# A change to a kernel

A Trainium2 kernel in raw Bass. Each change is traced through the code before it is run; then its result is given, and at the end why.

## The inputs

From the reference program:

~~~python
D_MODEL = 1024
BATCH = 1
SEQ = 1024
DEPTH = 2
HEAD_DIM = 64
A_HEADS = D_MODEL // 4 // HEAD_DIM
A_WIDTH = A_HEADS * HEAD_DIM
B_HEADS = D_MODEL // 2 // (2 * HEAD_DIM)
B_QK = B_HEADS * 2 * HEAD_DIM
B_V = B_HEADS * 2 * HEAD_DIM
C_WIDTH = D_MODEL // 4
MIX_WIDTH = A_WIDTH + B_V + C_WIDTH
IN_COLS = 3 * A_WIDTH + 2 * B_QK + B_V + 3 * C_WIDTH
SPLITS = (A_WIDTH, 2 * A_WIDTH, 3 * A_WIDTH,
          3 * A_WIDTH + B_QK, 3 * A_WIDTH + 2 * B_QK, 3 * A_WIDTH + 2 * B_QK + B_V,
          3 * A_WIDTH + 2 * B_QK + B_V + C_WIDTH, 3 * A_WIDTH + 2 * B_QK + B_V + 2 * C_WIDTH)
DILATED_PATTERNS = ((128, 1), (512, 4), (2048, 16))
Q_BLOCK = 128
CONV_WIDTH = 3
D_FF = ((8 * D_MODEL // 3 + 127) // 128) * 128
ROPE_THETA = 500000.0
ROPE_FRACTION = 4
NORM_EPS = 1e-6
SUBLN_EPS = 1e-5
kernel_name = "hybrid_dilated_diffattn_shortconv_block"
_drawn_inputs = setup_inputs
def setup_inputs(seed: int = 0) -> dict:
    key = jax.random.key(seed)
    ks = jax.random.split(key, 16)
    def nrm(k, shape, scale):
        return jax.random.normal(k, shape, jnp.float32) * scale
    return {
        "x": nrm(ks[0], (BATCH, SEQ, D_MODEL), 1.0),
        "positions": jnp.tile(jnp.arange(SEQ, dtype=jnp.int32)[None, :], (BATCH, 1)),
        "norm_mix_g": 1.0 + nrm(ks[1], (DEPTH, D_MODEL), 0.05),
        "w_in": nrm(ks[2], (DEPTH, D_MODEL, IN_COLS), D_MODEL ** -0.5),
        "lambda_q1": nrm(ks[3], (DEPTH, HEAD_DIM), 0.1),
        "lambda_k1": nrm(ks[4], (DEPTH, HEAD_DIM), 0.1),
        "lambda_q2": nrm(ks[5], (DEPTH, HEAD_DIM), 0.1),
        "lambda_k2": nrm(ks[6], (DEPTH, HEAD_DIM), 0.1),
        "subln_g": 1.0 + nrm(ks[7], (DEPTH, 2 * HEAD_DIM), 0.05),
        "conv_mix_w": nrm(ks[8], (DEPTH, CONV_WIDTH, C_WIDTH), CONV_WIDTH ** -0.5),
        "w_out": nrm(ks[9], (DEPTH, MIX_WIDTH, D_MODEL), MIX_WIDTH ** -0.5),
        "norm_ffn_g": 1.0 + nrm(ks[10], (DEPTH, D_MODEL), 0.05),
        "w_up": nrm(ks[11], (DEPTH, D_MODEL, 2 * D_FF), D_MODEL ** -0.5),
        "conv_ffn_w": nrm(ks[12], (DEPTH, CONV_WIDTH, D_FF), CONV_WIDTH ** -0.5),
        "w_down": nrm(ks[13], (DEPTH, D_FF, D_MODEL), D_FF ** -0.5),
        "final_g": 1.0 + nrm(ks[14], (D_MODEL,), 0.05),
    }
def setup_inputs(seed=0):
    import zlib
    import numpy as np
    out = dict(_drawn_inputs(seed))
    spreads = {}
    factors = {}
    for name, (base, spread) in spreads.items():
        noise = np.random.default_rng([zlib.crc32(name.encode()), seed]).standard_normal(out[name].shape)
        drawn = base * np.exp(spread * noise) if base else spread * noise
        out[name] = __import__('jax').numpy.asarray(drawn.astype(out[name].dtype))
    for name, factor in factors.items():
        out[name] = (out[name] * factor).astype(out[name].dtype)
    return out
~~~

## The kernel

This version passes the check below. Parts that the changes do not touch are left out, as marked.

~~~python
import math
from contextlib import ExitStack
import numpy as np
import concourse.bass as bass
import concourse.mybir as mybir
P = 128
D_MODEL = 1024
SEQ = 1024
DEPTH = 2
HEAD_DIM = 64
A_UNITS = D_MODEL // 4 // P
B_UNITS = D_MODEL // 2 // P
# ... lines 13 to 15 left out
KT = D_MODEL // P
QB = SEQ // P
HALF = 512
TAPS = 3
# ... lines 20 to 25 stand in the diff
MIX_UNITS = A_UNITS + B_UNITS + C_UNITS
# ... lines 27 to 32 stand in the diff
V_CONV_MIX = 2 * KT
V_CONV_FFN = V_CONV_MIX + TAPS * C_UNITS
V_SUBLN = V_CONV_FFN + TAPS * F_TILES
# ... lines 36 to 38 left out
V_NEG_LAM = V_ONE_LESS + 1
V_SUBLN_SCALED = V_NEG_LAM + 1
NV = V_SUBLN_SCALED + 1
TWO_PI = 2 * math.pi
# ... lines 43 to 45 left out
ROUNDER = 1.5 * 2 ** 23
SIN_END = 3.1415925
class Seen:
# ... lines 49 to 52 left out
        return self.count[semaphore]
    def settle(self, engine):
        for semaphore, n in self.count.items():
# ... lines 56 to 62 stand in the diff
    with ctx:
        def sbuf(name, shape, dtype=f32):
            return ctx.enter_context(nc.sbuf_tensor(name, shape, dtype))
        def sem(name):
            return ctx.enter_context(nc.semaphore(name))
        h = sbuf("h", [P, KT, SEQ])
        x_hi = sbuf("x_hi", [P, KT, SEQ], f32r)
        x_lo = sbuf("x_lo", [P, KT, SEQ], f32r)
        stage = sbuf("stage", [P, W_SLOTS, D_MODEL])
        w_hi = sbuf("w_hi", [P, W_SLOTS, D_MODEL], f32r)
        w_lo = sbuf("w_lo", [P, W_SLOTS, D_MODEL], f32r)
        mix_hi = sbuf("mix_hi", [P, SEQ], f32r)
        mix_lo = sbuf("mix_lo", [P, SEQ], f32r)
        q_cur, k_cur = sbuf("q_cur", [P, SEQ]), sbuf("k_cur", [P, SEQ])
        v_cur = sbuf("v_cur", [P, QB, P])
        q_next, k_next = sbuf("q_next", [P, SEQ]), sbuf("k_next", [P, SEQ])
        v_next = sbuf("v_next", [P, SEQ])
        shuffled = sbuf("shuffled", [P, SEQ])
        prob = sbuf("prob", [P, 2, 2, SEQ])
        prob_t = sbuf("prob_t", [P, 2, HALF])
        heads = sbuf("heads", [P, QB, P])
        square = sbuf("square", [P, P])
        rstd_all = sbuf("rstd_all", [P, SEQ])
        padded = sbuf("padded", [P, TAPS - 1 + SEQ])
        cos_t, sin_t = sbuf("cos_t", [P, SEQ]), sbuf("sin_t", [P, SEQ])
        eye, ones = sbuf("eye", [P, P]), sbuf("ones", [P, P])
# ... lines 89 to 96 stand in the diff
        neg_top = sbuf("neg_top", [P, 2, 2])
        total, share = sbuf("total", [P, 2, 2]), sbuf("share", [P, 2, 2])
# ... lines 99 to 125 stand in the diff
        spread_done = sem("spread_done")
        rstd_ready = sem("rstd_ready")
        cur_ready = sem("cur_ready")
        next_ready, next_free = sem("next_ready"), sem("next_free")
        v_ready, v_turned = sem("v_ready"), sem("v_turned")
        v_kept = sem("v_kept")
        score_done, score_free = sem("score_done"), sem("score_free")
        top_ready, exp_done = sem("top_ready"), sem("exp_done")
        prob_ready, prob_free = sem("prob_ready"), sem("prob_free")
        turned_done, turned_out = sem("turned_done"), sem("turned_out")
        head_done, head_free = sem("head_done"), sem("head_free")
        head_sums_ready = sem("head_sums_ready")
        heads_ready = sem("heads_ready")
        heads_turned = sem("heads_turned")
# ... lines 140 to 146 stand in the diff
        block = ctx.enter_context(nc.Block())
# ... lines 148 to 157 stand in the diff
                    sp.wait_ge(stage_free, seen(stage_free))
                    sp.dma_start(stage[:, s, :], rounds[bass.ds(r, 1), s, :, :].rearrange("o p n -> (o p) n"))\
                      .then_inc(stage_full[s], 16)
                seen.settle(sp)
            for m in range(KT):
                sp.wait_ge(out_ready, m + 1)
                sp.dma_start(out_t[m * P:(m + 1) * P, :], h[:, m, :]).then_inc(out_done, 16)
            sp.wait_ge(out_done, 16 * KT)
        @block.gpsimd
        def _(pool):
            seen = Seen()
            pool.sem_inc(stage_free, W_SLOTS)
            with pool.Fori(0, TILES // W_SLOTS):
                for s in range(W_SLOTS):
                    pool.wait_ge(stage_full[s], seen(stage_full[s], 16))
                    pool.wait_ge(w_free, seen(w_free))
                    pool.tensor_copy(w_hi[:, s, :], stage[:, s, :]).then_inc(pool_seq, 1)
# ... lines 175 to 178 left out
                    pool.sem_inc(w_ready, 1)
                    pool.sem_inc(stage_free, 1)
                seen.settle(pool)
        @block.tensor
        def _(pe):
            seen = Seen()
            slot = [0]
            def next_slot():
                s = slot[0]
                slot[0] = (s + 1) % W_SLOTS
                return s
            def three_pass(out, slices, moving, start, stop):
                (s, w), (hi, lo) = slices, moving
# ... lines 192 to 219 stand in the diff
                        t = slice(n * HALF, (n + 1) * HALF)
                        begun, ended = three_pass(bank(DOWN + 2 * (m % pairs) + n), (s, slice(m * P, (m + 1) * P)),
                                                  (mix_hi[:, t], mix_lo[:, t]), True, True)
# ... lines 223 to 248 stand in the diff
                pe.wait_ge(score_free, seen(score_free))
                keys = (i + 1) * P
                rows = slice(HEAD_DIM * j, HEAD_DIM * (j + 1))
                for n in range(0, keys, HALF):
                    wide = min(HALF, keys - n)
                    last = pe.matmul(ps[:, SCORE + 2 * j + n // HALF, 0:wide], q_cur[rows, i * P:(i + 1) * P],
                                     k_cur[rows, n:n + wide], start=True, stop=True)
                last.then_inc(score_done, 1)
            def turn(source, blocks):
                for b in range(blocks):
                    last = pe.transpose(ps[:, TURNED, b * P:(b + 1) * P], source[:, b * P:(b + 1) * P], eye[:, :])
                last.then_inc(turned_done, 1)
# ... lines 261 to 266 left out
            def end_attend(i, dilated):
                todo = groups(i, dilated)
                pe.wait_ge(head_free, seen(head_free))
                for n, (j, b0, blocks) in enumerate(todo):
# ... lines 271 to 276 left out
                    for b in range(b0, b0 + blocks):
                        dims = slice(HEAD_DIM * j, HEAD_DIM * (j + 1)) if dilated else slice(0, P)
                        last = pe.matmul(ps[:, HEAD, dims], prob_t[:, n % 2, (b - b0) * P:(b - b0 + 1) * P],
                                         v_cur[:, b, dims], start=b == 0, stop=b == i)
                last.then_inc(head_done, 1)
            def turn_v():
                pe.wait_ge(v_ready, seen(v_ready))
                for b in range(QB):
                    last = pe.transpose(ps[:, TURNED + b // 4, (b % 4) * P:(b % 4 + 1) * P],
                                        v_next[:, b * P:(b + 1) * P], eye[:, :])
                last.then_inc(v_turned, 1)
            def turn_heads():
                pe.wait_ge(heads_ready, seen(heads_ready))
                for b in range(QB):
                    last = pe.transpose(ps[:, SCORE + b // 4, (b % 4) * P:(b % 4 + 1) * P], heads[:, b, :], eye[:, :])
                last.then_inc(heads_turned, 1)
            def unit(dilated):
                for i in range(QB):
# ... lines 295 to 305 left out
                    if i:
                        end_attend(i - 1, dilated)
                start_attend(QB - 1, dilated)
                end_attend(QB - 1, dilated)
                s = next_slot()
                project_half(s, 0)
# ... lines 312 to 325 stand in the diff
                    unit(True)
                    seen.settle(pe)
                with pe.Fori(0, B_UNITS - 1):
# ... lines 329 to 331 left out
                for _ in range(3):
                    project()
                down()
                down(last=True)
# ... lines 336 to 342 stand in the diff
                    for _ in range(2):
                        project()
                        project()
                        down()
# ... lines 347 to 366 stand in the diff
            def keep_turned(out):
                act.wait_ge(turned_done, seen(turned_done))
                act.activation(out, ps[:, TURNED, 0:out.shape[-1]], ACT.Copy).then_inc(turned_out, 1)
            def keep_v():
                act.wait_ge(v_turned, seen(v_turned))
                act.activation(v_cur[:, :, :].rearrange("p b d -> p (b d)"), bank(TURNED, 2), ACT.Copy)\
                   .then_inc(v_kept, 1)
            def keep_next():
                for new, cur in ((q_next, q_cur), (k_next, k_cur)):
                    act.wait_ge(next_ready, seen(next_ready))
                    act.activation(cur[:, :], new[:, :], ACT.Copy).then_inc(act_seq, 1)
                    act.wait_ge(act_seq, seen(act_seq))
                act.sem_inc(cur_ready, 1)
                act.sem_inc(next_free, 1)
            def keep_head(i, dilated):
                act.wait_ge(head_done, seen(head_done))
                if dilated:
                    for j in range(2):
                        dims = slice(HEAD_DIM * j, HEAD_DIM * (j + 1))
                        act.activation(heads[:, i, dims], ps[:, HEAD, dims], ACT.Copy, scale=share[:, i % 2, j:j + 1])\
                           .then_inc(act_seq, 1)
                        act.wait_ge(act_seq, seen(act_seq))
                else:
                    act.activation(heads[:, i, :], ps[:, HEAD, 0:P], ACT.Copy).then_inc(act_seq, 1)
                    act.wait_ge(act_seq, seen(act_seq))
                    act.activation(square[:, :], ps[:, HEAD, 0:P], ACT.Square, accum_out=head_sums[:, i:i + 1])\
                       .then_inc(act_seq, 1)
                    act.wait_ge(act_seq, seen(act_seq))
                act.sem_inc(head_free, 1)
# ... lines 396 to 401 left out
            def keep_hi(source):
                act.wait_ge(value_ready, seen(value_ready))
                act.activation(mix_hi[:, :], source, ACT.Copy).then_inc(hi_ready, 1)
            def unit(dilated, next_attends=True):
# ... lines 406 to 408 left out
                for i in range(QB):
                    sizes = [min(4, i + 1 - b) for _ in range(2 if dilated else 1) for b in range(0, i + 1, 4)]
                    for n in range(max(2, len(sizes))):
                        if n < len(sizes):
                            keep_turned(prob_t[:, n % 2, 0:sizes[n] * P])
                        if n < 2 and i + 1 < QB:
                            exps(i + 1, 1 - n, dilated)
                    act.wait_ge(turned_done, seen.count[turned_done]).then_inc(prob_free, 1)
                    keep_head(i, dilated)
                act.sem_inc(heads_ready if dilated else head_sums_ready, 1)
# ... lines 419 to 426 stand in the diff
            def hidden(f):
                conv_center(k_next[:, :], taps[:, TAPS * (f % 2) + 2:TAPS * (f % 2) + 3])
                act.wait_ge(conv_ready, seen(conv_ready))
# ... lines 430 to 443 stand in the diff
            with act.Fori(0, DEPTH):
                keep_rstd()
                keep_next()
# ... lines 447 to 451 left out
                    unit(False)
                    seen.settle(act)
                unit(False, next_attends=False)
# ... lines 455 to 462 stand in the diff
                seen.settle(act)
                with act.Fori(0, (F_TILES - 2) // 2):
# ... lines 465 to 489 stand in the diff
                   .then_inc(dve_seq, 1)
# ... lines 491 to 502 stand in the diff
                dve.wait_ge(dve_seq, seen(dve_seq))
                dve.tensor_scalar(y.bitcast(i32), mean.bitcast(i32), 1, None, ALU.arith_shift_right)\
                   .then_inc(dve_seq, 1)
                dve.wait_ge(dve_seq, seen(dve_seq))
                dve.tensor_scalar(y.bitcast(i32), y.bitcast(i32), -1.0, float(0x5F3759DF), ALU.mult, ALU.add)\
                   .then_inc(dve_seq, 1)
                dve.wait_ge(dve_seq, seen(dve_seq))
                for _ in range(3):
                    dve.scalar_tensor_tensor(t, y, -0.5, y, ALU.mult, ALU.mult).then_inc(dve_seq, 1)
                    dve.wait_ge(dve_seq, seen(dve_seq))
                    dve.tensor_tensor(t, t, mean, ALU.mult).then_inc(dve_seq, 1)
                    dve.wait_ge(dve_seq, seen(dve_seq))
                    dve.scalar_tensor_tensor(y, t, 1.5, y, ALU.add, ALU.mult).then_inc(dve_seq, 1)
                    dve.wait_ge(dve_seq, seen(dve_seq))
                return y
            def start_norm():
# ... lines 519 to 524 left out
                dve.sem_inc(diag_ready, 1)
                dve.wait_ge(rstd_ready, seen(rstd_ready))
            def rotate(x):
                swap = [p ^ (ROPE_DIMS // 2) for p in range(32)]
                dve.stream_shuffle(shuffled[:, :], x[:, :], swap).then_inc(dve_seq, 1)
                dve.wait_ge(dve_seq, seen(dve_seq))
                dve.tensor_tensor(shuffled[:, :], shuffled[:, :], sin_t[:, :], ALU.mult).then_inc(dve_seq, 1)
                dve.wait_ge(dve_seq, seen(dve_seq))
                dve.tensor_tensor(x[:, :], x[:, :], cos_t[:, :], ALU.mult).then_inc(dve_seq, 1)
                dve.wait_ge(dve_seq, seen(dve_seq))
                dve.tensor_tensor(x[:, :], x[:, :], shuffled[:, :], ALU.add).then_inc(dve_seq, 1)
                dve.wait_ge(dve_seq, seen(dve_seq))
                dve.sem_inc(next_ready, 1)
            def tops(i, dilated):
# ... lines 539 to 541 left out
                for j in (1, 0):
# ... lines 543 to 548 left out
                    dve.sem_inc(top_ready, 1)
                    if i < QB - 1:
                        dve.sem_inc(score_free, 1)
            def weigh(i):
                keys, at = (i + 1) * P, i % 2
                for j in (1, 0):
# ... lines 555 to 563 left out
                    dve.sem_inc(prob_ready, 1)
            def subtract(i):
# ... lines 566 to 575 left out
                dve.scalar_tensor_tensor(p0, p0, share[:, at, 0:1], p1, ALU.mult, ALU.add).then_inc(dve_seq, 1)
                dve.wait_ge(dve_seq, seen(dve_seq))
                dve.sem_inc(prob_ready, 1)
            def keep_lo(source, gain=1.0):
                dve.wait_ge(hi_ready, seen(hi_ready))
                dve.scalar_tensor_tensor(mix_lo[:, :], source, gain, mix_hi[:, :].bitcast(f32),
                                         ALU.mult, ALU.subtract).then_inc(dve_seq, 1)
                dve.wait_ge(dve_seq, seen(dve_seq))
                dve.sem_inc(mix_ready, 1)
            def unit(dilated, next_attends=True):
# ... lines 586 to 598 left out
                if not dilated:
# ... lines 600 to 605 left out
                    dve.sem_inc(heads_ready, 1)
# ... lines 607 to 614 left out
                if next_attends:
                    dve.sem_inc(v_ready, 1)
                    dve.sem_inc(score_free, 2)
            def conv_taps(out, tap):
                dve.wait_ge(gate_used, seen(gate_used))
                for back in (1, 2):
# ... lines 621 to 634 stand in the diff
                dve.wait_ge(silu_done, seen(silu_done))
                dve.tensor_tensor(k_next[:, :], k_next[:, :], q_next[:, :], ALU.mult).then_inc(dve_seq, 1)
                dve.wait_ge(dve_seq, seen(dve_seq))
                dve.sem_inc(value_ready, 1)
                keep_lo(k_next[:, :])
            dve.memset(ones[:, :], 1.0).then_inc(dve_seq, 1)
            dve.wait_ge(dve_seq, seen(dve_seq))
            dve.memset(padded[:, 0:TAPS - 1], 0.0).then_inc(dve_seq, 1)
            dve.wait_ge(dve_seq, seen(dve_seq))
# ... lines 644 to 690 stand in the diff
                dve.tensor_tensor(vec[:, layer, c], lam_exp[:, 2 * layer + 1:2 * layer + 2],
                                  lam_exp[:, 2 * layer:2 * layer + 1], ALU.subtract).then_inc(dve_seq, 1)
                dve.wait_ge(dve_seq, seen(dve_seq))
                dve.tensor_tensor(vec[:, layer, c], vec[:, layer, c],
                                  vec[:, layer, V_LAM_INIT:V_LAM_INIT + 1], ALU.subtract).then_inc(dve_seq, 1)
                dve.wait_ge(dve_seq, seen(dve_seq))
                dve.tensor_tensor(vec[:, layer, V_SUBLN_SCALED:V_SUBLN_SCALED + 1],
                                  vec[:, layer, V_SUBLN:V_SUBLN + 1],
                                  vec[:, layer, V_ONE_LESS:V_ONE_LESS + 1], ALU.mult).then_inc(dve_seq, 1)
# ... lines 700 to 713 stand in the diff
                seen.settle(dve)
                with dve.Fori(0, A_UNITS):
# ... lines 716 to 723 left out
                def gate(c, x):
                    dve.tensor_tensor(padded[:, TAPS - 1:], c[:, :], x[:, :], ALU.mult).then_inc(dve_seq, 1)
                    dve.wait_ge(dve_seq, seen(dve_seq))
                    dve.sem_inc(gate_ready, 1)
                def convolve(u, b, c):
                    conv_taps(c, lambda j: lay[:, V_CONV_MIX + TAPS * u + j:V_CONV_MIX + TAPS * u + j + 1])
                    dve.tensor_tensor(heads_flat, b[:, :], c[:, :], ALU.mult).then_inc(dve_seq, 1)
# ... lines 731 to 734 left out
                dve.sem_inc(value_ready, 1)
                evacuate(1, second[0])
                keep_lo(heads_flat)
                for out in second[1:]:
                    for n in range(2):
                        evacuate(n, out)
                gate(second[1], second[2])
                convolve(1, second[0], second[1])
                for m in range(KT):
                    add_down(m)
# ... lines 745 to 756 stand in the diff
                    load_taps(pair * (2 * TAPS) + V_CONV_FFN, 2)
                    hidden(0)
                    hidden(1)
                    seen.settle(dve)
                add_last_down(V_NEXT_G)
# ... lines 762 to 768 stand in the diff
def by_feature(a):
    return np.reshape(a, (-1, P)).T
def weight_stream(w_in, w_out, w_up, w_down):
    def projection(w, c):
        return w[:, c:c + P].reshape(KT, P, P).transpose(1, 0, 2).reshape(P, KT * P)
# ... lines 774 to 780 left out
    for layer in range(DEPTH):
# ... lines 782 to 796 left out
def kernel(x, positions, norm_mix_g, w_in, lambda_q1, lambda_k1, lambda_q2, lambda_k2, subln_g, conv_mix_w,
# ... lines 798 to 803 left out
        np.asarray(a) for a in (x, positions, norm_mix_g, w_in, lambda_q1, lambda_k1, lambda_q2, lambda_k2,
                                subln_g, conv_mix_w, w_out, norm_ffn_g, w_up, conv_ffn_w, w_down, final_g))
    vectors = np.zeros((P, DEPTH, NV), np.float32)
    for layer in range(DEPTH):
        v = vectors[:, layer]
        v[:, V_FFN_G:V_FFN_G + KT] = by_feature(norm_ffn_g[layer])
        v[:, V_NEXT_G:V_NEXT_G + KT] = by_feature(norm_mix_g[layer + 1] if layer + 1 < DEPTH else final_g)
        for j in range(TAPS):
            v[:, V_CONV_MIX + j:V_CONV_FFN:TAPS] = by_feature(conv_mix_w[layer, j])
            v[:, V_CONV_FFN + j:V_SUBLN:TAPS] = by_feature(conv_ffn_w[layer, j])
        v[:, V_SUBLN] = subln_g[layer]
        for n, a in enumerate((lambda_q1, lambda_k1, lambda_q2, lambda_k2)):
# ... lines 816 to 834 stand in the diff
    nc = bacc.Bacc("TRN2", target_bir_lowering=False, num_devices=1)
    ins = [nc.dram_tensor(n, a.shape, mybir.dt.from_np(a.dtype), kind="ExternalInput").ap() for n, a in arrays.items()]
    out = nc.dram_tensor("out_t", (D_MODEL, SEQ), mybir.dt.float32, kind="ExternalOutput").ap()
    build(nc, *ins, out)
    result = run_bass_kernel_spmd(nc, [arrays], core_ids=[0])
    return np.ascontiguousarray(result.results[0]["out_t"].T)[None]
~~~

## The check

Each version is built for the chip and then run in the instruction-level simulator with its race detector on. The run must end, and the outputs must be finite and agree with the reference within bounds. A version can fail by a data race, a semaphore race, a deadlock, NaN or inf, wrong values, a read of memory that it has not written, or a refusal by the build. The simulator fills memory that was never written with NaN and refuses most reads of bytes that still belong to an earlier tile. The race detector takes semaphore waits and drains, with what follows from them, as order. Queue order serves between TensorE's matmuls and transposes, except in the row-tile case below; on another engine it does not order a compute instruction's write after an earlier compute instruction's read, whatever the distance. It also counts as data races, when nothing orders them, two engines on one PSUM bank and 32-partition quadrant, reads included; two matmuls from different row tiles of one tiling mode into one bank and quadrant; and two Pool instructions in which different Q7 cores both read or both write the same 16 partitions, the cores being counted from each operand's start partition. A wait on an engine's compute instruction covers its earlier compute instructions. Most reads of SBUF or PSUM bytes last written under another tensor's name are refused, padding included.

## Change 1, to the kernel above

~~~diff
--- before.py
+++ after.py
@@ -20,6 +20,9 @@
 DILATED = ((128, 1), (512, 4), (2048, 16))
 ROPE_DIMS = HEAD_DIM // 4
 ROPE_THETA = 500000.0
+ROPE_PAIRS = ROPE_DIMS // 2
+CHUNKS = P // ROPE_PAIRS
+CHUNK = SEQ // CHUNKS
 NORM_EPS, SUBLN_EPS = 1e-6, 1e-5
 SCALE = HEAD_DIM ** -0.5
 NEG = -1e30
@@ -27,6 +30,7 @@
 LAYER_TILES = 4 * MIX_UNITS + 3 * F_TILES
 TILES = DEPTH * LAYER_TILES
 W_SLOTS = 2
+SQUARES_BEHIND = 3
 DOWN_PAIRS = 3
 FILLED = 4
 V_FFN_G, V_NEXT_G = 0, KT
@@ -56,7 +60,7 @@
             if n:
                 engine.wait_ge(semaphore, n).then_inc(semaphore, -n)
                 self.count[semaphore] = 0
-def build(nc, x_t, positions, stream, vectors, first_g, columns, identity, masks, out_t):
+def build(nc, x_t, positions, stream, vectors, first_g, frequency, identity, masks, out_t):
     f32, f32r, bf16, i32 = (mybir.dt.float32, mybir.dt.float32r, mybir.dt.bfloat16, mybir.dt.int32)
     ALU, ACT = mybir.AluOpType, mybir.ActivationFunctionType
     ctx = ExitStack()
@@ -89,8 +93,8 @@
         mask = sbuf("mask", [P, 3, SEQ], bf16)
         vec = sbuf("vec", [P, DEPTH, NV])
         lay = sbuf("lay", [P, NV])
-        g0 = sbuf("g0", [P, KT])
-        col = sbuf("col", [P, 2])
+        gain = sbuf("gain", [P, KT])
+        freq = sbuf("freq", [P, 1])
         taps = sbuf("taps", [P, 2 * TAPS])
         lam = sbuf("lam", [P, 2 * DEPTH])
         lam_exp = sbuf("lam_exp", [P, 2 * DEPTH])
@@ -99,27 +103,32 @@
         head_sums = sbuf("head_sums", [P, QB])
         rs = sbuf("rs", [P, 4, QB])
         ps = ctx.enter_context(nc.psum_tensor("ps", [P, 8, HALF], f32))
-        turns, angle = q_next, k_next
-        squares = (q_cur, k_cur)
+        squares = (q_cur[:, :], k_cur[:, :], prob[:, 0, 1, :], prob[:, 1, 1, :])
         diagonal = prob[:, 0, 0, :]
         heads_flat = heads[:, :, :].rearrange("p b d -> p (b d)")
+        place, angle, turns, minus_sin, plus_sin, cosine = (
+            heads_flat[:, n * CHUNK:(n + 1) * CHUNK] for n in range(6))
         def bank(b, n=1):
             return ps[:, b:b + n, :].rearrange("p b t -> p (b t)")
         PROJ, SCORE, TURNED, HEAD = 0, 2, 6, 7
         DOWN = SCORE
+        SPARE = SCORE + 2
         stage_full = [sem(f"stage_full{s}") for s in range(W_SLOTS)]
         stage_free = sem("stage_free")
         w_ready, w_free = sem("w_ready"), sem("w_free")
         pool_seq = sem("pool_seq")
-        consts_in, pos_in = sem("consts_in"), sem("pos_in")
+        vectors_in, gain_in = sem("vectors_in"), sem("gain_in")
+        eye_in, masks_in = sem("eye_in"), sem("masks_in")
+        pos_in, tables_in = sem("pos_in"), sem("tables_in")
         x_in = [sem(f"x_in{m}") for m in range(KT)]
-        consts_pe = sem("consts_pe")
+        lam_ready = sem("lam_ready")
         dve_seq, act_seq = sem("dve_seq"), sem("act_seq")
-        x_ready = sem("x_ready")
+        x_lo_ready = sem("x_lo_ready")
         half_done, half_free = sem("half_done"), sem("half_free")
         down_done, down_free = sem("down_done"), sem("down_free")
         mix_ready = sem("mix_ready")
-        h_new, x_hi_ready = sem("h_new"), sem("x_hi_ready")
+        h_new = sem("h_new")
+        x_hi_ready, x_hi_kept = sem("x_hi_ready"), sem("x_hi_kept")
         squares_ready, squares_used = sem("squares_ready"), sem("squares_used")
         sum_done = sem("sum_done")
         diag_ready = sem("diag_ready")
@@ -140,7 +149,7 @@
         value_ready, hi_ready = sem("value_ready"), sem("hi_ready")
         gate_ready, gate_used = sem("gate_ready"), sem("gate_used")
         conv_ready, silu_done = sem("conv_ready"), sem("silu_done")
-        angle_ready, trig_done = sem("angle_ready"), sem("trig_done")
+        angle_ready, tables_free = sem("angle_ready"), sem("tables_free")
         lam_summed = sem("lam_summed")
         lam_exped = sem("lam_exped")
         out_ready, out_done = sem("out_ready"), sem("out_done")
@@ -148,10 +157,7 @@
         @block.sync
         def _(sp):
             seen = Seen()
-            for source, tile in ((vectors, vec[:, :, :].rearrange("p l v -> p (l v)")), (first_g, g0[:, :]),
-                                 (columns, col[:, :]), (identity, eye[:, :]),
-                                 (masks, mask[:, :, :].rearrange("p m t -> p (m t)"))):
-                sp.dma_start(tile, source).then_inc(consts_in, 16)
+            sp.dma_start(vec[:, :, :].rearrange("p l v -> p (l v)"), vectors).then_inc(vectors_in, 16)
             rounds = stream.rearrange("(r s) p n -> r s p n", s=W_SLOTS)
             with sp.Fori(0, TILES // W_SLOTS) as r:
                 for s in range(W_SLOTS):
@@ -192,28 +198,28 @@
                 first = pe.matmul(out, w_hi[:, s, w], hi, start=start, stop=False)
                 pe.matmul(out, w_hi[:, s, w], lo, start=False, stop=False)
                 return first, pe.matmul(out, w_lo[:, s, w], hi, start=False, stop=stop)
-            def project_half(s, n, first=False):
+            def project_half(s, n):
                 t = slice(n * HALF, (n + 1) * HALF)
                 if n == 0:
                     pe.wait_ge(w_ready, seen(w_ready))
                 pe.wait_ge(half_free, seen(half_free))
                 for k in range(KT):
-                    if first and n == 0:
-                        pe.wait_ge(x_ready, seen(x_ready))
                     begun, last = three_pass(bank(PROJ + n), (s, slice(k * P, (k + 1) * P)),
                                              (x_hi[:, k, t], x_lo[:, k, t]), k == 0, k == KT - 1)
                     if n == 0 and k == 0:
                         begun.then_inc(w_free, 1)
                 last.then_inc(half_done, 1)
-            def project(first=False):
+            def project():
                 s = next_slot()
                 for n in range(2):
-                    project_half(s, n, first)
+                    project_half(s, n)
             def down(last=False):
                 pairs = 2 if last else DOWN_PAIRS
                 s = next_slot()
                 pe.wait_ge(w_ready, seen(w_ready))
                 pe.wait_ge(mix_ready, seen(mix_ready))
+                if last:
+                    pe.wait_ge(down_free, seen(down_free))
                 for m in range(KT):
                     pe.wait_ge(down_free, seen(down_free))
                     for n in range(2):
@@ -223,26 +229,58 @@
                         if m == 0 and n == 0:
                             begun.then_inc(w_free, 1)
                     ended.then_inc(down_done, 1)
-                    if last and m:
-                        sum_squares(m - 1)
+                    if last and m >= SQUARES_BEHIND:
+                        sum_squares(m - SQUARES_BEHIND)
                 if last:
-                    sum_squares(KT - 1)
+                    pe.sem_inc(down_free, 1)
             def sum_squares(m):
                 pe.wait_ge(squares_ready, seen(squares_ready))
                 for b in range(QB):
-                    last = pe.matmul(ps[:, HEAD, b:b + 1], squares[m % 2][:, b * P:(b + 1) * P], ones[:, 0:1],
+                    last = pe.matmul(ps[:, HEAD, b:b + 1], squares[m % 4][:, b * P:(b + 1) * P], ones[:, 0:1],
                                      start=m == 0 and b == 0, stop=m == KT - 1, skip_group_check=True)
                 if m == KT - 1:
                     last.then_inc(sum_done, 1)
-                elif m < KT - 2:
+                elif m < KT - 4:
                     last.then_inc(squares_used, 1)
-            def start_normed():
-                project(first=True)
+            def spread():
                 pe.wait_ge(diag_ready, seen(diag_ready))
                 for n in range(2):
                     last = pe.matmul(bank(SCORE + n), ones[:, :], diagonal[:, n * HALF:(n + 1) * HALF],
                                      start=True, stop=True)
                 last.then_inc(spread_done, 1)
+            def start_normed():
+                slots = (next_slot(), next_slot())
+                banks = (PROJ, SPARE)
+                pe.wait_ge(half_free, seen(half_free, 2))
+                for s, first_bank in zip(slots, banks):
+                    pe.wait_ge(w_ready, seen(w_ready))
+                    for k in range(KT):
+                        w = slice(k * P, (k + 1) * P)
+                        if s == slots[0]:
+                            pe.wait_ge(x_hi_ready, seen(x_hi_ready))
+                        for n in range(2):
+                            t = slice(n * HALF, (n + 1) * HALF)
+                            begun = pe.matmul(bank(first_bank + n), w_hi[:, s, w], x_hi[:, k, t],
+                                              start=k == 0, stop=False)
+                            if s == slots[0] and k == 0 and n == 0:
+                                begun.then_inc(w_free, 1)
+                            pe.matmul(bank(first_bank + n), w_lo[:, s, w], x_hi[:, k, t], start=False, stop=False)
+                        if s == slots[0] and 1 <= k <= SQUARES_BEHIND:
+                            sum_squares(KT - SQUARES_BEHIND + k - 1)
+                for s, first_bank in zip(slots, banks):
+                    for k in range(KT):
+                        w = slice(k * P, (k + 1) * P)
+                        if s == slots[0]:
+                            pe.wait_ge(x_lo_ready, seen(x_lo_ready))
+                        for n in range(2):
+                            last = pe.matmul(bank(first_bank + n), w_hi[:, s, w], x_lo[:, k, n * HALF:(n + 1) * HALF],
+                                             start=False, stop=k == KT - 1)
+                            if k == KT - 1:
+                                last.then_inc(half_done, 1)
+                            elif s == slots[1] and k == 0 and n == 0:
+                                last.then_inc(w_free, 1)
+                    if s == slots[0]:
+                        spread()
             def scores(i, j):
                 if i == 0 and j == 1:
                     pe.wait_ge(cur_ready, seen(cur_ready))
@@ -312,14 +350,14 @@
                 turn_heads()
                 project_half(s, 1)
                 down()
-            pe.wait_ge(consts_pe, seen(consts_pe))
+            pe.wait_ge(lam_ready, seen(lam_ready))
             pe.matmul(ps[:, TURNED, 0:2 * DEPTH], ones[:, :], lam[:, :], start=True, stop=True).then_inc(lam_summed, 1)
-            for m in range(KT):
+            for m in range(KT - SQUARES_BEHIND):
                 sum_squares(m)
+            pe.wait_ge(eye_in, 16)
             seen.settle(pe)
             with pe.Fori(0, DEPTH):
                 start_normed()
-                project()
                 project()
                 seen.settle(pe)
                 with pe.Fori(0, A_UNITS):
@@ -336,7 +374,6 @@
                 start_normed()
                 project()
                 project()
-                project()
                 down()
                 seen.settle(pe)
                 with pe.Fori(0, (F_TILES - 2) // 2):
@@ -347,20 +384,32 @@
                     seen.settle(pe)
                 down(last=True)
                 seen.settle(pe)
-            pe.wait_ge(diag_ready, seen(diag_ready))
-            for n in range(2):
-                last = pe.matmul(bank(SCORE + n), ones[:, :], diagonal[:, n * HALF:(n + 1) * HALF],
-                                 start=True, stop=True)
-            last.then_inc(spread_done, 1)
+            for m in range(KT - SQUARES_BEHIND, KT):
+                sum_squares(m)
+            spread()
         @block.scalar
         def _(act):
             seen = Seen()
-            def prepare(m, g):
-                act.wait_ge(h_new, seen(h_new))
-                act.activation(x_hi[:, m, :], h[:, m, :], ACT.Copy, scale=g).then_inc(x_hi_ready, 1)
-                if m >= 2:
+            def square_tile(m, loaded):
+                if loaded:
+                    act.wait_ge(x_in[m], 16)
+                else:
+                    act.wait_ge(h_new, seen(h_new))
+                if m >= 4:
                     act.wait_ge(squares_used, seen(squares_used))
-                act.activation(squares[m % 2][:, :], h[:, m, :], ACT.Square).then_inc(squares_ready, 1)
+                act.activation(squares[m % 4], h[:, m, :], ACT.Square).then_inc(squares_ready, 1)
+            def head_tile(m):
+                act.activation(x_hi[:, m, :], h[:, m, :], ACT.Copy, scale=gain[:, m:m + 1]).then_inc(act_seq, 1)
+                act.wait_ge(act_seq, seen(act_seq))
+                act.sem_inc(x_hi_ready, 1)
+                act.sem_inc(x_hi_kept, 1)
+            def prepare(loaded=False):
+                for m in range(KT):
+                    square_tile(m, loaded)
+                    if SQUARES_BEHIND + 1 <= m < KT - 1:
+                        head_tile(m - SQUARES_BEHIND - 1)
+                for m in range(KT - SQUARES_BEHIND - 2, KT):
+                    head_tile(m)
             def keep_rstd():
                 act.wait_ge(spread_done, seen(spread_done))
                 act.activation(rstd_all[:, :], bank(SCORE, 2), ACT.Copy).then_inc(rstd_ready, 1)
@@ -419,8 +468,8 @@
                 if next_attends:
                     keep_next()
                 act.wait_ge(heads_turned, seen(heads_turned))
-                gain = 1.0 if dilated else lay[:, V_SUBLN_SCALED:V_SUBLN_SCALED + 1]
-                act.activation(mix_hi[:, :], bank(SCORE, 2), ACT.Copy, scale=gain).then_inc(hi_ready, 1)
+                head_gain = 1.0 if dilated else lay[:, V_SUBLN_SCALED:V_SUBLN_SCALED + 1]
+                act.activation(mix_hi[:, :], bank(SCORE, 2), ACT.Copy, scale=head_gain).then_inc(hi_ready, 1)
             def conv_center(out, tap):
                 act.wait_ge(gate_ready, seen(gate_ready))
                 act.activation(out, padded[:, TAPS - 1:], ACT.Copy, scale=tap).then_inc(gate_used, 1)
@@ -430,14 +479,24 @@
                 act.activation(k_next[:, :], k_next[:, :], ACT.Silu).then_inc(silu_done, 1)
                 keep_hi(k_next[:, :])
             act.sem_inc(head_free, 1)
-            act.dma_start(v_next[:, :].bitcast(i32), positions).then_inc(pos_in, 16)
+            act.dma_start(place.bitcast(i32), positions).then_inc(pos_in, 16)
+            act.dma_start(freq[:, :], frequency).then_inc(pos_in, 16)
+            act.dma_start(gain[:, :], first_g).then_inc(gain_in, 16)
             for m in range(KT):
                 act.dma_start(h[:, m, :], x_t[m * P:(m + 1) * P, :]).then_inc(x_in[m], 16)
-            for m in range(KT):
-                prepare(m, g0[:, m:m + 1])
-            for wave, out in ((angle, sin_t), (turns, cos_t)):
-                act.wait_ge(angle_ready, seen(angle_ready))
-                act.activation(out[:, :], wave[:, :], ACT.Sin).then_inc(trig_done, 1)
+            act.dma_start(eye[:, :], identity).then_inc(eye_in, 16)
+            act.dma_start(mask[:, :, :].rearrange("p m t -> p (m t)"), masks).then_inc(masks_in, 16)
+            act.wait_ge(angle_ready, seen(angle_ready))
+            for wave, out in ((turns, minus_sin), (angle, plus_sin), (place, cosine)):
+                act.activation(out, wave, ACT.Sin).then_inc(act_seq, 1)
+            act.wait_ge(act_seq, seen(act_seq, 3))
+            act.wait_ge(tables_free, 1)
+            for head in (0, HEAD_DIM):
+                for row, table, source in ((head, sin_t, minus_sin), (head + ROPE_PAIRS, sin_t, plus_sin),
+                                           (head, cos_t, cosine), (head + ROPE_PAIRS, cos_t, cosine)):
+                    act.dma_start(table[row:row + ROPE_PAIRS, :], source).then_inc(tables_in, 16)
+            act.wait_ge(gain_in, 16)
+            prepare(loaded=True)
             act.wait_ge(lam_summed, seen(lam_summed))
             act.activation(lam_exp[:, :], ps[:, TURNED, 0:2 * DEPTH], ACT.Exp).then_inc(lam_exped, 1)
             seen.settle(act)
@@ -455,8 +514,7 @@
                 for u, out in enumerate((k_next[:, :], k_cur[:, :])):
                     conv_center(out, lay[:, V_CONV_MIX + TAPS * u + 2:V_CONV_MIX + TAPS * u + 3])
                     keep_hi(heads_flat)
-                for m in range(KT):
-                    prepare(m, lay[:, V_FFN_G + m:V_FFN_G + m + 1])
+                prepare()
                 keep_rstd()
                 hidden(0)
                 hidden(1)
@@ -465,25 +523,26 @@
                     hidden(0)
                     hidden(1)
                     seen.settle(act)
-                for m in range(KT):
-                    prepare(m, lay[:, V_NEXT_G + m:V_NEXT_G + m + 1])
+                prepare()
                 seen.settle(act)
             keep_rstd()
         @block.vector
         def _(dve):
             seen = Seen()
-            def evacuate(n, out):
+            def evacuate(n, out, first_bank=PROJ):
                 t = slice(n * HALF, (n + 1) * HALF)
                 dve.wait_ge(half_done, seen(half_done))
-                dve.tensor_tensor(out[:, t], bank(PROJ + n), rstd_all[:, t], ALU.mult).then_inc(dve_seq, 1)
-                dve.wait_ge(dve_seq, seen(dve_seq))
-                dve.sem_inc(half_free, 1)
-            def absorb(m, g):
-                dve.wait_ge(x_hi_ready, seen(x_hi_ready))
-                dve.scalar_tensor_tensor(x_lo[:, m, :], h[:, m, :], g, x_hi[:, m, :].bitcast(f32),
-                                         ALU.mult, ALU.subtract).then_inc(dve_seq, 1)
-                dve.wait_ge(dve_seq, seen(dve_seq))
-                dve.sem_inc(x_ready, 1)
+                dve.tensor_tensor(out[:, t], bank(first_bank + n), rstd_all[:, t], ALU.mult).then_inc(dve_seq, 1)
+                dve.wait_ge(dve_seq, seen(dve_seq))
+                if first_bank == PROJ:
+                    dve.sem_inc(half_free, 1)
+            def absorb():
+                for m in range(KT):
+                    dve.wait_ge(x_hi_kept, seen(x_hi_kept))
+                    dve.scalar_tensor_tensor(x_lo[:, m, :], h[:, m, :], gain[:, m:m + 1], x_hi[:, m, :].bitcast(f32),
+                                             ALU.mult, ALU.subtract).then_inc(dve_seq, 1)
+                    dve.wait_ge(dve_seq, seen(dve_seq))
+                    dve.sem_inc(x_lo_ready, 1)
             def add_down(m, pairs=DOWN_PAIRS):
                 dve.wait_ge(down_done, seen(down_done))
                 dve.tensor_tensor(h[:, m, :], bank(DOWN + 2 * (m % pairs), 2), h[:, m, :], ALU.add)\
@@ -491,12 +550,11 @@
                 dve.wait_ge(dve_seq, seen(dve_seq))
                 dve.sem_inc(down_free, 1)
             def add_last_down(g):
+                dve.tensor_copy(gain[:, :], lay[:, g:g + KT]).then_inc(dve_seq, 1)
+                dve.wait_ge(dve_seq, seen(dve_seq))
                 for m in range(KT):
                     add_down(m, 2)
                     dve.sem_inc(h_new, 1)
-                    if m:
-                        absorb(m - 1, lay[:, g + m - 1:g + m])
-                absorb(KT - 1, lay[:, g + KT - 1:g + KT])
             def rsqrt(sums, width, eps):
                 mean, y, t = rs[:, 0, :], rs[:, 1, :], rs[:, 2, :]
                 dve.tensor_scalar(mean, sums, 1.0 / width, eps, ALU.mult, ALU.add).then_inc(dve_seq, 1)
@@ -621,14 +679,14 @@
                     dve.scalar_tensor_tensor(out[:, :], padded[:, TAPS - 1 - back:TAPS - 1 - back + SEQ],
                                              tap(TAPS - 1 - back), out[:, :], ALU.mult, ALU.add).then_inc(dve_seq, 1)
                     dve.wait_ge(dve_seq, seen(dve_seq))
-            def hidden(f, down=True):
+            def hidden(f, down=True, up_bank=PROJ):
                 for n in range(2):
                     evacuate(n, padded[:, TAPS - 1:])
                 dve.sem_inc(gate_ready, 1)
                 conv_taps(k_next, lambda j: taps[:, TAPS * (f % 2) + j:TAPS * (f % 2) + j + 1])
                 dve.sem_inc(conv_ready, 1)
                 for n in range(2):
-                    evacuate(n, q_next)
+                    evacuate(n, q_next, up_bank)
                 if down:
                     for m in range(KT):
                         add_down(m)
@@ -644,47 +702,42 @@
             dve.sem_inc(half_free, 2)
             dve.sem_inc(down_free, DOWN_PAIRS)
             dve.sem_inc(w_free, 1)
-            dve.wait_ge(consts_in, seen(consts_in, 16 * 5))
+            dve.wait_ge(vectors_in, 16)
             for layer in range(DEPTH):
                 for n in range(2):
                     c = V_LAMBDA + 2 * n
                     dve.tensor_tensor(lam[:, 2 * layer + n:2 * layer + n + 1], vec[:, layer, c:c + 1],
                                       vec[:, layer, c + 1:c + 2], ALU.mult).then_inc(dve_seq, 1)
                     dve.wait_ge(dve_seq, seen(dve_seq))
-            dve.sem_inc(consts_pe, 1)
-            dve.wait_ge(pos_in, seen(pos_in, 16))
-            dve.tensor_copy(angle[:, :], v_next[:, :].bitcast(i32)).then_inc(dve_seq, 1)
-            dve.wait_ge(dve_seq, seen(dve_seq))
-            dve.tensor_scalar(angle[:, :], angle[:, :], col[:, 0:1], None, ALU.mult).then_inc(dve_seq, 1)
-            dve.wait_ge(dve_seq, seen(dve_seq))
-            dve.tensor_scalar(turns[:, :], angle[:, :], 1 / TWO_PI, None, ALU.mult).then_inc(dve_seq, 1)
-            dve.wait_ge(dve_seq, seen(dve_seq))
-            dve.tensor_scalar(turns[:, :], turns[:, :], ROUNDER, None, ALU.add).then_inc(dve_seq, 1)
-            dve.wait_ge(dve_seq, seen(dve_seq))
-            dve.tensor_scalar(turns[:, :], turns[:, :], -ROUNDER, None, ALU.add).then_inc(dve_seq, 1)
+            dve.sem_inc(lam_ready, 1)
+            dve.wait_ge(pos_in, 32)
+            dve.tensor_copy(angle, place.bitcast(i32)).then_inc(dve_seq, 1)
+            dve.wait_ge(dve_seq, seen(dve_seq))
+            dve.tensor_scalar(angle, angle, freq[:, 0:1], None, ALU.mult).then_inc(dve_seq, 1)
+            dve.wait_ge(dve_seq, seen(dve_seq))
+            dve.tensor_scalar(turns, angle, 1 / TWO_PI, None, ALU.mult).then_inc(dve_seq, 1)
+            dve.wait_ge(dve_seq, seen(dve_seq))
+            dve.tensor_scalar(turns, turns, ROUNDER, None, ALU.add).then_inc(dve_seq, 1)
+            dve.wait_ge(dve_seq, seen(dve_seq))
+            dve.tensor_scalar(turns, turns, -ROUNDER, None, ALU.add).then_inc(dve_seq, 1)
             dve.wait_ge(dve_seq, seen(dve_seq))
             for part in (TURN_A, TURN_B, TURN_C):
-                dve.scalar_tensor_tensor(angle[:, :], turns[:, :], -part, angle[:, :], ALU.mult, ALU.add).then_inc(dve_seq, 1)
-                dve.wait_ge(dve_seq, seen(dve_seq))
-            dve.tensor_scalar(angle[:, :], angle[:, :], -SIN_END, SIN_END, ALU.max, ALU.min).then_inc(dve_seq, 1)
+                dve.scalar_tensor_tensor(angle, turns, -part, angle, ALU.mult, ALU.add).then_inc(dve_seq, 1)
+                dve.wait_ge(dve_seq, seen(dve_seq))
+            dve.tensor_scalar(angle, angle, -SIN_END, SIN_END, ALU.max, ALU.min).then_inc(dve_seq, 1)
+            dve.wait_ge(dve_seq, seen(dve_seq))
+            dve.tensor_scalar(turns, angle, -1.0, None, ALU.mult).then_inc(dve_seq, 1)
+            dve.wait_ge(dve_seq, seen(dve_seq))
+            dve.tensor_tensor(place, turns, angle, ALU.min).then_inc(dve_seq, 1)
+            dve.wait_ge(dve_seq, seen(dve_seq))
+            dve.tensor_scalar(place, place, math.pi / 2, None, ALU.add).then_inc(dve_seq, 1)
             dve.wait_ge(dve_seq, seen(dve_seq))
             dve.sem_inc(angle_ready, 1)
-            dve.tensor_scalar(turns[:, :], angle[:, :], -1.0, None, ALU.mult).then_inc(dve_seq, 1)
-            dve.wait_ge(dve_seq, seen(dve_seq))
-            dve.tensor_tensor(turns[:, :], turns[:, :], angle[:, :], ALU.min).then_inc(dve_seq, 1)
-            dve.wait_ge(dve_seq, seen(dve_seq))
-            dve.tensor_scalar(turns[:, :], turns[:, :], math.pi / 2, None, ALU.add).then_inc(dve_seq, 1)
-            dve.wait_ge(dve_seq, seen(dve_seq))
-            dve.sem_inc(angle_ready, 1)
-            for m in range(KT):
-                dve.wait_ge(x_in[m], seen(x_in[m], 16))
-                dve.sem_inc(h_new, 1)
-                if m:
-                    absorb(m - 1, g0[:, m - 1:m])
-            absorb(KT - 1, g0[:, KT - 1:KT])
-            dve.wait_ge(trig_done, seen(trig_done, 2))
-            dve.tensor_scalar(sin_t[:, :], sin_t[:, :], col[:, 1:2], None, ALU.mult).then_inc(dve_seq, 1)
-            dve.wait_ge(dve_seq, seen(dve_seq))
+            dve.memset(sin_t[:, :], 0.0).then_inc(dve_seq, 1)
+            dve.wait_ge(dve_seq, seen(dve_seq))
+            dve.memset(cos_t[:, :], 1.0).then_inc(dve_seq, 1)
+            dve.wait_ge(dve_seq, seen(dve_seq))
+            dve.sem_inc(tables_free, 1)
             dve.wait_ge(lam_exped, seen(lam_exped))
             for layer in range(DEPTH):
                 c = slice(V_NEG_LAM, V_NEG_LAM + 1)
@@ -700,14 +753,20 @@
                 dve.wait_ge(dve_seq, seen(dve_seq))
             seen.settle(dve)
             with dve.Fori(0, DEPTH) as layer:
-                dve.tensor_copy(lay[:, :], vec[:, bass.ds(layer, 1), :].rearrange("p o v -> p (o v)")).then_inc(dve_seq, 1)
-                dve.wait_ge(dve_seq, seen(dve_seq))
+                absorb()
+                dve.tensor_copy(lay[:, :], vec[:, bass.ds(layer, 1), :].rearrange("p o v -> p (o v)"))\
+                   .then_inc(dve_seq, 1)
+                dve.wait_ge(dve_seq, seen(dve_seq))
+                dve.wait_ge(eye_in, 16)
                 start_norm()
+                for out, first_bank in ((q_next, PROJ), (k_next, SPARE)):
+                    for n in range(2):
+                        evacuate(n, out, first_bank)
                 dve.sem_inc(score_free, 2)
-                for out in (q_next, k_next):
-                    for n in range(2):
-                        evacuate(n, out)
-                    rotate(out)
+                dve.wait_ge(tables_in, 16 * 8)
+                rotate(q_next)
+                rotate(k_next)
+                dve.wait_ge(masks_in, 16)
                 for n in range(2):
                     evacuate(n, v_next)
                 dve.sem_inc(v_ready, 1)
@@ -745,12 +804,13 @@
                 dve.sem_inc(value_ready, 1)
                 keep_lo(heads_flat)
                 add_last_down(V_FFN_G)
+                absorb()
                 start_norm()
                 def load_taps(at, n):
                     dve.tensor_copy(taps[:, 0:TAPS * n], lay[:, bass.ds(at, TAPS * n)]).then_inc(dve_seq, 1)
                     dve.wait_ge(dve_seq, seen(dve_seq))
                 load_taps(V_CONV_FFN, 2)
-                hidden(0, down=False)
+                hidden(0, down=False, up_bank=SPARE)
                 hidden(1)
                 seen.settle(dve)
                 with dve.Fori(1, F_TILES // 2) as pair:
@@ -762,7 +822,7 @@
                 seen.settle(dve)
             start_norm()
             for m in range(KT):
-                dve.scalar_tensor_tensor(h[:, m, :], h[:, m, :], lay[:, V_NEXT_G + m:V_NEXT_G + m + 1],
+                dve.scalar_tensor_tensor(h[:, m, :], h[:, m, :], gain[:, m:m + 1],
                                          rstd_all[:, :], ALU.mult, ALU.mult).then_inc(dve_seq, 1)
                 dve.wait_ge(dve_seq, seen(dve_seq))
                 dve.sem_inc(out_ready, 1)
@@ -816,19 +876,15 @@
             v[:HEAD_DIM, V_LAMBDA + n] = a[layer]
         lam_init = 0.8 - 0.6 * math.exp(-0.3 * layer)
         v[:, V_LAM_INIT], v[:, V_ONE_LESS] = lam_init, 1.0 - lam_init
-    columns = np.zeros((P, 2), np.float32)
-    half = ROPE_DIMS // 2
-    freq = (np.float32(ROPE_THETA) ** (-(np.arange(half, dtype=np.float32) * np.float32(2.0) / ROPE_DIMS)))
-    for start in (0, HEAD_DIM):
-        columns[start:start + half] = np.stack([freq, -np.ones(half)], axis=1)
-        columns[start + half:start + ROPE_DIMS] = np.stack([freq, np.ones(half)], axis=1)
+    freq = (np.float32(ROPE_THETA) ** (-(np.arange(ROPE_PAIRS, dtype=np.float32) * np.float32(2.0) / ROPE_DIMS)))
+    chunks = np.reshape(positions, (1, CHUNKS, CHUNK))
     arrays = {
         "x_t": np.ascontiguousarray(x[0].T),
-        "positions": np.ascontiguousarray(np.broadcast_to(positions, (P, SEQ))),
+        "positions": np.broadcast_to(chunks, (ROPE_PAIRS, CHUNKS, CHUNK)).reshape(P, CHUNK).copy(),
         "stream": weight_stream(w_in, w_out, w_up, w_down),
         "vectors": vectors.reshape(P, DEPTH * NV),
         "first_g": np.ascontiguousarray(by_feature(norm_mix_g[0])),
-        "columns": columns,
+        "frequency": np.repeat(freq, CHUNKS)[:, None].astype(np.float32),
         "identity": np.eye(P, dtype=np.float32),
         "masks": dilated_masks().reshape(P, 3 * SEQ).astype(ml_dtypes.bfloat16),
     }
~~~

### Trace

1. The hunks, in order.
   - Constants: ROPE_PAIRS=8, CHUNKS=16, CHUNK=64, SQUARES_BEHIND=3.
   - Buffers: `g0` and `col` become `gain` [128,8] and `freq` [128,1]. Four squares buffers are used (`q_cur`, `k_cur`, two rows of `prob`). The RoPE work areas are 64-column pieces of `heads`. `SPARE`=4 is added.
   - Semaphores: the constants except `freq` get one each; `x_lo_ready`, `x_hi_kept`, `tables_free` and others are added.
   - Of the constants, SP loads only `vec`.
   - PE: `project` loses its wait, `down(last)` takes and returns a `down_free` credit, squares run three behind, and `start_normed` handles two tiles in banks 0-1 and 4-5.
   - ACT: `prepare` is reordered, and the tables are built from Sin plus eight DMAs.
   - DVE: `evacuate` takes a bank, `absorb` follows each tile's head, `gain` is copied, and the RoPE arithmetic and setup change.
   - Host: positions are chunked and `frequency` is repeated.

2. RoPE layout. Partition p holds pair p//16 and chunk p%16: `np.repeat(freq, CHUNKS)` and the (8,16,64) broadcast reshaped to (128,64) agree. `table[row:row+8, :]` has 8×1024 = 8192 elements and the source 128×64 = 8192. Flat order puts source partition 16r+c//64 at row r, column c, so pair r gets positions 0..1023. Do the values match the old ones? `turns` = -angle gives -sin for rows 0-7 and 64-71; `angle` gives +sin for rows 8-15 and 72-79; `place` = min(-a,a)+π/2 gives cosine. Other rows are 0 and 1 from the memsets, as frequency 0 gave before. Whether the DMA builder takes [8,1024] against [128,64] is not shown; counts match, and the source steps partitions only in dim 0, as the Trainium skill's "DMA: Bandwidth & Descriptors" requires of an SBUF side.

3. Table order. DVE waits for `pos_in` 32, the full count of both DMAs. `angle_ready` comes after all three waves. ACT waits for three `act_seq` increments, then `tables_free`, which follows both memsets, then issues the DMAs. DVE waits for `tables_in` 128 = 8×16 before `rotate`. Can `heads` be overwritten while a DMA reads it? `keep_head` follows `next_ready`, which follows that wait. Ordered.

4. Other constants. PE waits `eye_in` before its loop, and DVE waits it before `start_norm`. Masks are awaited by DVE before the attention loops; the mask-reading lines are left out. `gain` is awaited by ACT; DVE first reads it after `x_hi_kept`, which ACT raises later. `ones` is written before `lam_ready`, so PE's sums read written bytes.

5. Squares. `prepare` issues squares 0-4, head 0, square 5, head 1, square 6, head 2, square 7, then heads 3-7: eight heads in order. Squares 4..7 wait for `squares_used` 1..4; PE raises it for m<4. In the last down, m=3 runs sum 0, m=6 runs sum 3, m=7 runs sum 4; `start_normed` at k=1,2,3 runs sums 5,6,7. Could k=3 wait for head 3 for ever? Head 3 needs square 7, which needs sum 3, already issued. At startup, sums 0..4 come before the loop, and after the loop 5..7 run explicitly. Both ends balance at 8.

6. Squares bytes. Buffers `q_cur`, `k_cur`, `prob[:,0,1]` and `prob[:,1,1]` are disjoint from `diagonal` = `prob[:,0,0]`. Buffer 0 is rewritten by square 4 after sum 0. Sums 4..7 raise no such semaphore, but the next writers follow `sum_done`, the diagonal, `spread` and `keep_rstd`.

7. `down_free`. Three credits start. After D ordinary downs, the extra wait needs 8D-2 adds, m=0 needs 8D-1 (old m=6, pair 0), m=1 needs 8D (old m=7, pair 1), and m=2 needs the last down's m=0 add. So two pairs are protected, and bank 7 was released by old m=5 before the sum at m=3. PE's own increment restores three credits.

8. Does the mixed incrementer leave a wait ambiguous? In the mixing half the waits reach 17, PE adds 1, and the FFN down waits 18, 19, 20. By then sum 7 has waited for `squares_ready`, which follows `h_new` for m=7, so all DVE adds are ordered. At 21 a new DVE add is required. After the FFN last down, `settle` waits for 9, already met by the wait for m=7, then subtracts 9; later DVE increments only raise the value. The next unit's down follows sum 7 too.

9. Banks 4-5. The last down's m=7 sits in pair 1, banks 4-5. The second tile starts only after sum 7 in the first tile's pass, hence after DVE has added m=7. `spread` writes banks 2-3 after `diag_ready`, later than all adds. The evacuations of 4-5 precede `score_free`, which was moved below them, so score j=1 cannot overwrite `k_next`'s source. In the FFN, `down` waits for `mix_ready`, after `hidden(0)` evacuated bank 4-5.

10. Accumulation. Banks 0, 1, 4, 5 and 7 each hold one running sum, and each of the first four has one start at k=0 and one stop in the low pass. The Trainium skill's "PSUM — Partial Sum Buffer" says a start clears bits only in its own bank, so the interleaving costs nothing. The products are w_hi·x_hi, w_lo·x_hi and w_hi·x_lo, as before.

11. Weight and half credits. Tile a's first matmul raises `w_free`, letting Pool fill b's slot, used by the tile before a. The second increment comes on b's first low matmul, after a's last read. Two tiles, two increments. `half_free` is taken twice and returned twice by the PROJ evacuations; SPARE returns none. `half_done` is raised four times and awaited four. Tile totals stay 2+1 at a layer's start and 2+2 before the FFN down, so slot parity holds.

12. `x_hi`, `gain` and `h` reuse. The first `h_new` implies that PE passed every earlier projection, so rewriting `x_hi` is safe. `gain` is copied after the previous `absorb` waited for all eight `x_hi_kept`. The last `prepare` has no `absorb`; does the final scaling of `h` race with ACT's head reads? `start_norm` waits for `rstd_ready`, raised by an ACT instruction after them all, and each head waits on `act_seq`. Closed.

13. Startup cycle. ACT needs DVE's tables, then PE's sums 0..3; PE needs `lam_ready`, given before the RoPE work; DVE then needs `lam_exped`, which ACT gives after `prepare`. No step waits backwards. Inside the loop, DVE absorbs after heads that need only sums 0..3, then needs sums 5..7, which PE reaches without `x_lo`.

14. The riskiest access is the second tile's write to banks 4-5, closed by `sum_squares` at k=3 waiting on `squares_ready`. The remaining doubts are the reshaping DMA and the mixed `down_free` increments. A pass is the forecast.

Verdict before the run: it passes the check (chance of passing: 83 in 100).

### Result

The version passed the check.

## Why change 1 passed

A near version failed with a data race:

~~~text
PsumBankConflict: PSUM bank conflict (core 0): DVE READ(ps) and the earlier PE WRITE(ps) both use PSUM bank 2, partitions 0-31, and nothing orders them: the earlier instruction is PE instruction #2386 and engine DVE is only synchronized with PE instructions through #2377.
Prior Instruction I-1852 :  PE Matmult out=[dt.float32@ps_set+1024:[[4096, 128], [1, 512]]] in=[dt.float32r@mix_hi_set:[[1024, 128], [1, 512]], dt.float32r@w_lo_set+1280:[[2048, 128], [1, 128]]] start_tensor_calc=False stop_tensor_calc=True tile_size=(128, 128) tile_position=(0, 0) 
[cut]
~~~

From that version to this one:

~~~diff
--- before.py
+++ after.py
@@ -219,4 +219,6 @@
                 pe.wait_ge(w_ready, seen(w_ready))
                 pe.wait_ge(mix_ready, seen(mix_ready))
+                if last:
+                    pe.wait_ge(down_free, seen(down_free))
                 for m in range(KT):
                     pe.wait_ge(down_free, seen(down_free))
@@ -230,4 +232,6 @@
                     if last and m >= SQUARES_BEHIND:
                         sum_squares(m - SQUARES_BEHIND)
+                if last:
+                    pe.sem_inc(down_free, 1)
             def sum_squares(m):
                 pe.wait_ge(squares_ready, seen(squares_ready))
~~~

The place most likely to break is the last down, which cycles two bank pairs while `down_free` starts with `DOWN_PAIRS` = 3 credits. The code's credit count decides it. Take D earlier downs. Without the extra wait, m=2 needs only 8D adds, so it may write banks 2-3 before DVE has read this down's m=0 result there. With `if last: pe.wait_ge(down_free, seen(down_free))`, m=2 needs 8D+1 adds, which includes the m=0 add. m=0 and m=1 likewise need the old m=6 and m=7 adds, the previous users of their pairs.

The near version lacks both the wait and its returning `pe.sem_inc(down_free, 1)`. Its message gives PE's write to `ps_set+1024` (bank 2) with weights at `w_lo_set+1280`, which is slot 1 (1024) plus column 256, so m=2. The DVE read is likely `add_down(0, 2)`. PE #2386 is nine instructions after #2377, matching six matmuls for m=1 and three for m=2's first half, so DVE was synchronized through m=0's last matmul.

That one instruction on each engine may share a PSUM bank and quadrant only when ordered is stated by the message and by the Trainium skill's page "PSUM — Partial Sum Buffer". The returned credit keeps three available for ordinary downs. The effect of removing it alone was not run.

On a chip. No chip run of this version is shown, and a pass in the simulator leaves that open.

The trace in hindsight. Step 7 decided it: its 8D-2, 8D-1, 8D and m=2 counts recount correctly and cover the pair in the message. Step 8 is false where it says "the waits reach 17" and "waits 18, 19, 20". The printed ACT code has `unit(False, next_attends=False)` after its settle, and PE's matching unit, in left-out lines, contains a down. So the waits reach 8+8+9 = 25, the FFN down waits 26, 27, 28, and a new add is first required at 29, where the step has 21. Its ordering argument survives the shift of 8. The pass settles for the simulator the reshaping table DMAs of step 2 and the mixed increments of step 8. Step 4 leaves the mask reads to left-out lines.

To carry over. When a credit semaphore guards a rotation of buffers and one use rotates through fewer buffers than there are credits, count which release each acquire really implies, and check that withheld credits are returned before the full rotation resumes.
